# A change to a kernel

A Trainium2 kernel in raw Bass. Each change is traced through the code before it is run; then its result is given, and at the end why.

## The inputs

From the reference program:

~~~python
D_MODEL = 1024
BATCH = 1
SEQ = 512
DEPTH = 2
HEAD_DIM = 64
N_GROUP_HEADS = 4
GROUP_WIDTH = N_GROUP_HEADS * HEAD_DIM
N_MIXERS = 4
MIX_WIDTH = N_MIXERS * GROUP_WIDTH
ROPE_THETA = 500000.0
ROPE_FRACTION = 4
RMS_EPS = 1e-6
MOBA_BLOCK = 256
MOBA_TOPK = 3
MOBA_Q_CHUNK = 16
RWKV_DECAY_LORA = 64
RWKV_A_LORA = 64
RWKV_GATE_LORA = 128
RWKV_LN_EPS = 64e-5
RWKV_SPLITS = [GROUP_WIDTH, RWKV_DECAY_LORA, GROUP_WIDTH, GROUP_WIDTH, RWKV_A_LORA, RWKV_GATE_LORA]
RWKV_WIDTH = sum(RWKV_SPLITS)
SGU_CHUNK = 128
DIFF_QK_DIM = HEAD_DIM // 2
DIFF_Q_BLOCK = 128
DIFF_SUBLN_EPS = 1e-5
A_COLS = 3 * GROUP_WIDTH
B_COLS = RWKV_WIDTH
C_COLS = 2 * GROUP_WIDTH
D_COLS = 3 * GROUP_WIDTH
IN_WIDTH = A_COLS + B_COLS + C_COLS + D_COLS
N_EXPERT_GROUPS = 4
EXPERTS_PER_GROUP = 8
N_EXPERTS = N_EXPERT_GROUPS * EXPERTS_PER_GROUP
EXPERT_TOPK = 2
EXPERT_FF = D_MODEL // 2
MOE_ROW_BLOCK = 128
kernel_name = 'hybrid_moba_rwkv7_sgu_diffattn_hmoe'
~~~

The reference program's inputs, by name, type and shape:

~~~text
x: float32 [1, 512, 1024]
norm1_g: float32 [2, 1024]
w_in: float32 [2, 1024, 3072]
rwkv_mu: float32 [2, 1024]
rwkv_w0: float32 [2, 256]
rwkv_w2: float32 [2, 64, 256]
rwkv_a0: float32 [2, 256]
rwkv_a2: float32 [2, 64, 256]
rwkv_g2: float32 [2, 128, 256]
rwkv_kk: float32 [2, 256]
rwkv_ka: float32 [2, 256]
rwkv_rk: float32 [2, 4, 64]
rwkv_ln_g: float32 [2, 256]
rwkv_ln_b: float32 [2, 256]
sgu_ln_g: float32 [2, 256]
sgu_ln_b: float32 [2, 256]
sgu_w: float32 [2, 4, 128, 128]
sgu_b: float32 [2, 4, 128]
diff_lq1: float32 [2, 32]
diff_lk1: float32 [2, 32]
diff_lq2: float32 [2, 32]
diff_lk2: float32 [2, 32]
diff_subln_g: float32 [2, 64]
w_out: float32 [2, 1024, 1024]
norm2_g: float32 [2, 1024]
router_group_w: float32 [2, 1024, 4]
router_group_b: float32 [2, 4]
router_expert_w: float32 [2, 1024, 32]
router_expert_b: float32 [2, 32]
moe_w_gate: float32 [2, 32, 1024, 512]
moe_w_up: float32 [2, 32, 1024, 512]
moe_w_down: float32 [2, 32, 512, 1024]
final_g: float32 [1024]
~~~

## The kernel

This version passes the check below. Parts that the changes do not touch are left out, as marked.

~~~python
import math
from contextlib import ExitStack
import concourse.bass as bass
from concourse import mybir
import numpy as np
F32 = mybir.dt.float32
I32 = mybir.dt.int32
U8 = mybir.dt.uint8
ALU = mybir.AluOpType
ACT = mybir.ActivationFunctionType
AX = mybir.AxisListType
P = 128
SEQ, D, DEPTH = 512, 1024, 2
NT = SEQ // P
KD = D // P
HEADS, HD, GW = 4, 64, 256
NE, GROUPS, EPG, FF = 32, 4, 8, 512
KF = FF // P
CAP = 64
NOV = (2 * SEQ - NE) // CAP
ROWS = (NE + NOV) * CAP
ZB_N = 4
ZEROING = -(-(NE + NOV) // ZB_N) + -(-NOV // ZB_N)
NR = GROUPS + NE
BN = 512
NEG = -1.0e30
RMS_EPS, SUBLN_EPS, LN_EPS, RWKV_LN_EPS = 1e-6, 1e-5, 1e-5, 64e-5
LOG_DECAY = -math.exp(-0.5)
WARM = 24
UNITS_PER_STEP = [1] * 15 + [2, 1] * 3 + [1] * 12 + [0] * 2
LEVELS = [1, 2, 4, 8, 16, 32, 64]
def layout(fields):
    at, out = 0, {}
    for name, n in fields:
        out[name] = (at, n)
        at += n
    return out, at
CF, NCF = layout([("ident", P), ("causal", P), ("unit", 4 * P), ("head", P), ("ones", P),
                  ("cosA", NT * 8), ("sinA", NT * 8), ("cosD", NT * 4), ("sinD", NT * 4),
                  ("down4", GROUPS), ("down8", EPG), ("slot0", NE), ("hop", NE), ("blocks", NOV)])
PC, NPC = layout([("g1", KD), ("mu", 8), ("w0", 2), ("a0", 2), ("kk", 2), ("ka", 2), ("rk", 2),
                  ("lng", 2), ("lnb", 2), ("sgub", HEADS), ("g2", KD)])
PR, NPR = layout([("sgug", GW), ("sgub", GW), ("subln", HD), ("lq1", 32), ("lk1", 32), ("lq2", 32),
                  ("lk2", 32), ("lam", 1), ("oml", 1), ("rb", NR)])
def build(nc, x, w_in, w_out, pcol, prow, w2a2, g2, sguT, router, norm2_g, w_gate, w_up, w_down,
          final_g, cf, cm, out):
    ctx, of_layer = ExitStack(), ExitStack()
    with ctx:
        def sb(name, n, dt=F32):
            return ctx.enter_context(nc.sbuf_tensor(name, [P, n], dt))
        def view(t, lo, n, pat=None, **kw):
            v = t[:, lo:lo + n]
            return v.rearrange(pat, **kw) if pat else v
        sems = []
        def sem(name):
            sems.append(of_layer.enter_context(nc.semaphore(name)))
            return sems[-1]
        X = sb("X", NT * D)
        XNTb = sb("XNT", KD * SEQ)
        RING = sb("RING", 6 * 4096)
        TOK = sb("TOK", 4 * 2048)
        XSb = sb("XS", 8 * SEQ)
        SC = sb("SCAN", 4096)
# ... lines 64 to 67 left out
        OMU = sb("OMU", 8)
        OKA = sb("OKA", 2)
        RT = sb("ROUTER", KD * NR)
        SM = sb("SMALL", 300)
        IDX = sb("IDX", 8, I32)
        WT = sb("WT", 8)
        OVI = sb("OVI", NOV + 1, I32)
        PSALL = ctx.enter_context(nc.psum_tensor("banks", [P, 8 * BN], F32))
        PS = [PSALL[:, i * BN:(i + 1) * BN] for i in range(8)]
        def cst(name):
            lo, n = CF[name]
            return CFs[:, lo:lo + n]
        def pc(name, i):
            return PCs[:, PC[name][0] + i:PC[name][0] + i + 1]
        def pr(name):
            lo, n = PR[name]
            return PRs[:, lo:lo + n]
        X3 = X[:, :].rearrange("p (i d) -> p i d", i=NT)
        XNT = XNTb[:, :].rearrange("p (k t) -> p k t", k=KD)
        QKT = view(XNTb, 0, 2048, "p (j t) -> p j t", j=4)
        PB = view(XNTb, 2048, 2048, "p (b m t) -> p b m t", b=2, m=2)
        MT = view(XNTb, 0, 3072, "p (j t) -> p j t", j=6)
        SLOT = [RING[:, s * 4096:(s + 1) * 4096] for s in range(6)]
        SC0 = 3 * 4096
        XN = view(RING, SC0, 4096, "p (i d) -> p i d", i=NT)
        WORK = [view(RING, SC0 + 516 * i, 516) for i in range(7)]
        UB = view(RING, SC0, 4096, "p (u n) -> p u n", u=8)
        DB = view(RING, SC0 + 4096, 1024, "p (u n) -> p u n", u=8)
        EB = view(RING, SC0 + 5120, 1024, "p (u n) -> p u n", u=8)
        MB = view(RING, SC0 + 6144, 1024, "p (u n) -> p u n", u=8)
        FIN = [view(RING, SC0 + 6144 + 512 * i, 512) for i in range(2)]
        TT = view(RING, SC0 + 7168, 1536, "p (w m n) -> p w m n", w=3, m=4)
        ZB = view(RING, SC0 + 8704, 128)
        SA = view(RING, SC0 + 8832, 128)
        ST = view(RING, SC0 + 8960, 128)
        PT = view(RING, SC0 + 9088, 1024, "p (b t) -> p b t", b=2)
        Y = view(RING, SC0 + 10112, 1024, "p (c t) -> p c t", c=2)
        W2A2 = view(RING, SC0 + 11136, 256)
        G2 = view(RING, SC0 + 11392, 256)
        SGT = view(RING, SC0 + 11648, 512, "p (h t) -> p h t", h=HEADS)
        TK = [view(TOK, b * 2048, 2048, "p (i n) -> p i n", i=NT) for b in range(4)]
        QKV = {"A": TK[0], "D": TK[2]}
        BLOCK_TO = [TK[0], TK[1], TK[3], TK[2]]
        VAD, UV = TK[1], TK[3]
        XS = XSb[:, :].rearrange("p (g t) -> p g t", g=8)
        AR = view(SC, 0, 2048, "p (c m w t) -> p c m w t", c=2, m=4, w=2)
        BT = view(SC, 2048, 1024, "p (c t) -> p c t", c=2)
        KT = view(SC, 3072, 1024, "p (c t) -> p c t", c=2)
# ... lines 116 to 118 left out
        XR = view(TOK, 4096, 1024)
        XT = view(TOK, 6144, KD * P, "p (k s) -> p k s", k=KD)
        HS = view(XSb, 0, 256)
        HID = view(XSb, 256, 256)
        HT = view(XSb, 512, 256, "p (j s) -> p j s", j=2)
        YS = [view(XSb, 1280 + b * 512, 512) for b in range(2)]
        YG = [view(TOK, n * 1024, 1024) for n in range(8)]
        RW = view(XSb, 3328, 768)
        PICKS = view(XSb, 1024, (NT + 2) * NE)
        small_at = [0]
        def small(n):
            lo = small_at[0]
            small_at[0] += n
            assert small_at[0] <= 300
            return SM[:, lo:lo + n]
        ss1, rs1, ss2, rs2 = small(4), small(4), small(4), small(4)
        epend, enbeg, carry = small(8), small(8), small(8)
        nmx, sums, rsum = small(48), small(48), small(48)
        lamt, lamv = small(4), small(1)
        bnv, bns, srs = small(8), small(24), small(4)
        dss = small(16)
        xslots = nc.dram_tensor("x_slots", (ROWS, D), F32).ap()
        yslots = nc.dram_tensor("y_slots", (ROWS, D), F32).ap()
        xs_e = xslots.rearrange("(e s) d -> e s d", s=CAP)
        ys_e = yslots.rearrange("(e s) d -> e s d", s=CAP)
        def y_rows(e):
            return ys_e[bass.ds(e, 1)].rearrange("a s (n d) -> (a n) s d", n=2)
        xs_2 = xslots[0:NE * CAP].rearrange("(c s) d -> c s d", s=2 * CAP)
        wg_v = w_gate.rearrange("l e (p k) f -> (l e) p (k f)", p=P)
        wu_v = w_up.rearrange("l e (p k) f -> (l e) p (k f)", p=P)
        wd_v = w_down.rearrange("l e (k p) d -> (l e) p k d", p=P)
        const_in = ctx.enter_context(nc.semaphore("const_in"))
        x_in = ctx.enter_context(nc.semaphore("x_in"))
        first_norm = ctx.enter_context(nc.semaphore("first_norm"))
        slots_zeroed = ctx.enter_context(nc.semaphore("slots_zeroed"))
        zero_tile = ctx.enter_context(nc.semaphore("zero_tile"))
        masks_made = ctx.enter_context(nc.semaphore("masks_made"))
        scattered = ctx.enter_context(nc.semaphore("scattered"))
        gathered = [ctx.enter_context(nc.semaphore(f"gathered{n}")) for n in range(8)]
        with nc.Block() as block:
            @block.sync
            def _(sp):
                sp.dma_start(X3, x.rearrange("b (i p) d -> p (b i) d", p=P)).then_inc(x_in, 16)
                sp.dma_start(CFs[:, :], cf).then_inc(const_in, 16)
                sp.dma_start(SLOT[5][:, 0:14 * P], cm).then_inc(const_in, 16)
                sp.wait_ge(const_in, 32)
            @block.vector
            def _(dve):
                dve.wait_ge(const_in, 32)
                nc.vector.tensor_copy(CMs[:, :], SLOT[5][:, 0:14 * P]).then_inc(masks_made, 1)
                dve.wait_ge(first_norm, 4)
                nc.vector.tensor_scalar(rs1, ss1, 1.0 / D, RMS_EPS, ALU.mult, ALU.add).then_inc(first_norm, 1)
                dve.wait_ge(first_norm, 6)
                nc.vector.reciprocal(rs1, rs1).then_inc(first_norm, 1)
            @block.scalar
            def _(act):
                act.wait_ge(x_in, 16)
                for i in range(NT):
                    nc.scalar.activation(XNTb[:, i * D:(i + 1) * D], X3[:, i, :], ACT.Square,
                                         accum_out=ss1[:, i:i + 1]).then_inc(first_norm, 1)
                act.wait_ge(first_norm, 5)
                nc.scalar.activation(rs1, rs1, ACT.Sqrt).then_inc(first_norm, 1)
            @block.gpsimd
            def _(pool):
                nc.gpsimd.memset(XR, 0.0).then_inc(zero_tile, 1)
        params_in, pcol_in = sem("params_in"), sem("pcol_in")
        g2row_in = sem("g2row_in")
        slot_full = [sem(f"slot_full{s}") for s in range(6)]
        prep_done = sem("prep_done")
        n1_squares, n1_scaled = sem("n1_squares"), sem("n1_scaled")
        n1_turned = sem("n1_turned")
        n1_copied_a, n1_copied_v = sem("n1_copied_a"), sem("n1_copied_v")
        proj_ps, xs_scaled, xs_mixed, proj_copied = sem("proj_ps"), sem("xs_scaled"), sem("xs_mixed"), sem("proj_copied")
        lora_in = sem("lora_in")
        vec, gp, root_in, root_out = sem("vec"), sem("gp"), sem("root_in"), sem("root_out")
        cs_ready, exps_ready, scan_in, kk_sq = sem("cs_ready"), sem("exps_ready"), sem("scan_in"), sem("kk_sq")
        gelu_done, sgu_v, sgu_ps, sgu_w = sem("gelu_done"), sem("sgu_v"), sem("sgu_ps"), sem("sgu_w")
        roped = {m: sem(f"roped{m}") for m in "AD"}
        mix = {}
        for m in "AD":
            mix[m] = {n: sem(f"{n}{m}") for n in (
                "qk_ps", "qk_copied", "scores", "maxed", "exped", "probs", "pt_ps", "pt_copied", "o_ps", "o_done",
                "eye", "prod_ps", "prod_masked", "turn_ps", "turned", "m1_ps", "m1_copied",
                "de_ps", "de_merged", "z_ps", "z_copied", "sa_ps", "sa_copied", "y_ps", "y_copied", "s_ps", "s_done",
                "fin_in", "fin_ps", "fin_sq", "y_done") if (n, m) != ("probs", "A")}
        mixed_done, mt_ps, mt_a, mt_v = sem("mixed_done"), sem("mt_ps"), sem("mt_a"), sem("mt_v")
        res_ps, res_added = sem("res_ps"), sem("res_added")
        n2_squares, n2_scaled, n2_turned, n2_copied_a, n2_copied_v = (
            sem("n2_squares"), sem("n2_scaled"), sem("n2_turned"), sem("n2_copied_a"), sem("n2_copied_v"))
        logits, exp_in, exp_done, chosen, ranks, routed = sem("logits"), sem("exp_in"), sem("exp_done"), sem("chosen"), sem("ranks"), sem("routed")
        route_in, rt_scaled = sem("route_in"), sem("rt_scaled")
        xt_ps, xt_copied = sem("xt_ps"), sem("xt_copied")
        gate_ps, up_ps, gated, hidden = sem("gate_ps"), sem("up_ps"), sem("gated"), sem("hidden")
        ht_ps, ht_copied = sem("ht_ps"), sem("ht_copied")
        pe_passed = sem("pe_passed")
        y2_ps, y2_copied, y2_stored = sem("y2_ps"), sem("y2_copied"), [sem("y2_stored0"), sem("y2_stored1")]
        ov_in, ov_rows, ov_out, ov_st, ov_free, ov_end = (sem(f"ov_{n}") for n in ("in", "rows", "out", "st", "free", "end"))
        combined = sem("combined")
        rows_full, rows_sent = sem("rows_full"), sem("rows_sent")
        lam_in, sgu_done = sem("lam_in"), sem("sgu_done")
        PROJ = ([("b", g) for g in range(8)] + [("t", (0, 0))] + [("l", n) for n in range(6)]
                + [("n", c) for c in range(2)] + [("t", (0, i)) for i in range(1, NT)]
                + [("t", (b, i)) for b in range(1, 4) for i in range(NT)])
        LATE = PROJ.index(("t", (1, 1)))
        bank_of = [g % 8 if g < LATE else (0, 5)[g % 2] for g in range(len(PROJ))]
        def mixer_steps():
            steps = ([("P", q) for q in range(4)] + ["T"] + [("L", n) for n in range(1, 7)] + [(part, ch) for ch in range(4) for part in "ZBS"]
                     + ["F", "G"])
            rwkv = [(c, m, step) for c, m in ((0, "A"), (1, "D")) for step in steps]
            rwkv.remove((0, "A", "G"))
            units = [(m, u) for m in "AD" for u in range(18)]
            for g in range(LATE, len(PROJ)):
                yield "proj", (g,)
                for _ in range(4 if g == LATE else 1):
                    yield "rwkv", rwkv.pop(0)
                if PROJ[g] == ("t", (2, NT - 1)):
                    yield "sgu_in", ()
                if PROJ[g] == ("t", (3, 1)):
                    yield "sgu_out", ()
            for n, step in enumerate(rwkv):
                yield "rwkv", step
                for mu in [units.pop(0) for _ in range(UNITS_PER_STEP[n])]:
                    yield "attn", mu
        def run_mixers(**do):
            for kind, args in mixer_steps():
                if kind in do:
                    do[kind](*args)
        def copied(*group):
            return PROJ.index(group) - 7
        BLOCK_USED = [4, 8] + [PROJ.index(("t", (b, NT - 1))) + 1 for b in range(4)]
        MT_OF = {0: 0, 1: 1, 4: 2, 5: 3, 6: 4, 7: 5}
        unit_of = [(i, h) for i in range(NT) for h in range(HEADS)]
        with nc.Fori(0, DEPTH) as layer:
            with nc.Block() as block:
                @block.sync
                def _(sp):
                    one = bass.ds(layer, 1)
                    sp.dma_start(PCs[:, :], pcol[one].rearrange("a p n -> p (a n)")).then_inc(pcol_in, 16)
                    for n in range(6):
# ... lines 258 to 271 left out
                    def load(e, h, waits):
                        for m, v in enumerate((wg_v, wu_v, wd_v)):
                            s = (2 + 3 * h + m) % 6
                            sp.wait_ge(*waits[m])
                            src = v[bass.ds(layer * NE + e, 1)]
                            if m < 2:
                                sp.dma_start(SLOT[s], src.rearrange("a p n -> p (a n)")).then_inc(slot_full[s], 16)
                            else:
                                sp.dma_start(SLOT[s].rearrange("p (k d) -> p k d", k=KF),
                                             src.rearrange("a p k d -> p (a k) d")).then_inc(slot_full[s], 16)
# ... lines 282 to 284 left out
                    def load_rows(c):
                        sp.dma_start(XR, xs_2[bass.ds(c, 1)].rearrange("a s d -> s (a d)")).then_inc(rows_full, 16)
                    sp.wait_ge(rows_sent, 1)
                    load_rows(0)
                    with sp.Fori(1, NE // 2) as i:
                        sp.wait_ge(xt_ps, i)
                        load_rows(i)
                        for h in range(2):
                            e = 2 * i + h
                            load(e, h, [(gate_ps, e - 1), (up_ps, e - 1), (y2_ps, e - 1)])
                    sp.wait_ge(routed, 3)
                    nov = sp.value_load(OVI[0:1, NOV:NOV + 1], min_val=0, max_val=NOV)
                    sp.wait_ge(xt_ps, NE // 2)
                    sp.wait_ge(y2_ps, NE - 1)
                    sp.sem_inc(ov_free, 1)
                    with sp.If(nov > 0):
                        with sp.Fori(0, nov) as j:
                            e = sp.value_load(OVI[0:1, bass.ds(j, 1)], min_val=0, max_val=NE - 1)
                            w = layer * NE + e
                            sp.wait_ge(ov_free, j + 1)
                            sp.dma_start(XR[0:CAP, :], xs_e[bass.ds(j + NE, 1)].rearrange("a s d -> s (a d)")).then_inc(ov_rows, 16)
# ... lines 306 to 309 left out
                            sp.wait_ge(ov_out, j + 1)
                            sp.dma_start(y_rows(j + NE), YS[0]).then_inc(ov_st, 16)
                            sp.wait_ge(ov_st, 16 * (j + 1))
                            sp.sem_inc(ov_free, 1)
                    sp.sem_inc(ov_end, 1)
                @block.tensor
                def _(pe):
# ... lines 317 to 324 left out
                    def project(g):
# ... lines 326 to 352 left out
                        elif kind == "n":
                            pe.wait_ge(kk_sq, a + 1)
                            mm(bank[:, :], cst("head"), WORK[5 + a][:, 0:SEQ], start=True, stop=True).then_inc(proj_ps, 1)
                        else:
                            w, c = divmod(a, 2)
# ... lines 358 to 362 left out
                            if w == 0:
                                last = mm(bank[:, :], W2A2[0:64, cols], XS[0:64, 0, :], start=True, stop=True)
                            elif w == 1:
                                last = mm(bank[:, :], W2A2[64:128, cols], XS[64:128, 0, :], start=True, stop=True)
                            else:
                                pe.wait_ge(lora_in, 2)
                                last = mm(bank[:, :], G2[:, cols], XS[:, 5, :], start=True, stop=True)
                            last.then_inc(proj_ps, 1)
                    for g in range(LATE):
                        project(g)
                    def mix_positions():
                        pe.wait_ge(sgu_v, 1)
                        pe.wait_ge(sgu_w, 1)
                        for i in range(NT):
                            for h in range(HEADS):
                                last = mm(PS[6 + i // 2][:, (i % 2) * GW + h * HD:(i % 2) * GW + (h + 1) * HD],
                                          SGT[:, h, :], UV[:, i, GW + h * HD:GW + (h + 1) * HD], start=True, stop=True)
                        last.then_inc(sgu_ps, 1)
                    def rwkv(c, m, step):
# ... lines 382 to 385 left out
                        if step[0] == "P":
# ... lines 387 to 391 left out
                            for u in range(2 * step[1], 2 * step[1] + 2):
# ... lines 393 to 396 left out
                                ar = head(AR[:, c, ch, :, :], j).rearrange("p w t -> p (w t)")
                                mm(bank[:, 0:256], head(BT[:, c, t], j), ar, start=True, stop=True)
                                mm(bank[:, 256:512], head(KT[:, c, t], j), ar, start=True, stop=True).then_inc(s["prod_ps"], 1)
                            for j in range(2 if step[1] == 3 else 0):
                                for ch in range(4):
                                    last = mm(PS[3 + j][:, ch * P:(ch + 1) * P], head(AR[:, c, ch, 0, :], j),
                                              head(BT[:, c, ch * P:(ch + 1) * P], j), start=True, stop=True)
                                last.then_inc(s["prod_ps"], 1)
                        elif step == "T":
# ... lines 406 to 410 left out
                        elif step[0] == "L":
                            n = step[1]
                            for q in range(2):
# ... lines 414 to 418 left out
                                for w in range(4):
                                    u = 4 * q + w
                                    last = mm(PS[1 + q][:, w * P:(w + 1) * P], UB[:, u, 0:P], DB[:, u, :], start=True, stop=True)
                                last.then_inc(s["m1_ps"], 1)
                            for q in range(2):
                                pe.wait_ge(s["m1_copied"], 2 * (n - 1) + q + 1)
                                for side in range(2):
# ... lines 426 to 431 left out
                                    for w in range(4):
                                        u = 4 * q + w
                                        if side == 0:
                                            last = mm(PS[3][:, w * P:(w + 1) * P], EB[:, u, :], MB[:, u, :], start=True, stop=True)
                                        else:
                                            last = mm(PS[4][:, w * P:(w + 1) * P], MB[:, u, :], EB[:, u, :], start=True, stop=True)
                                    last.then_inc(s["de_ps"], 1)
                        elif step[0] == "Z":
# ... lines 440 to 446 left out
                            if ch:
                                last = mm(PS[1][:, 0:P], AR[:, c, ch, 0, :], ST, start=False, stop=True)
                            last.then_inc(s["z_ps"], 1)
                        elif step[0] == "B":
                            ch = step[1]
                            pe.wait_ge(s["z_copied"], ch + 1)
                            for j in range(2):
                                last = mm(PS[2][:, hc(j)], EB[:, 2 * ch + j, :], ZB[:, hc(j)], start=True, stop=True)
                            last.then_inc(s["sa_ps"], 1)
                        elif step[0] == "S":
                            ch = step[1]
                            pe.wait_ge(s["sa_copied"], ch + 1)
                            if ch < 3:
                                mm(PS[4][:, 0:P], TT[:, 0, ch, :], SA, start=True, stop=False)
                                last = mm(PS[4][:, 0:P], TT[:, 1, ch, :], TT[:, 2, ch, :], start=False, stop=True)
                                last.then_inc(s["s_ps"], 1)
                            if ch:
                                pe.wait_ge(s["y_copied"], ch)
                            for j in range(2):
                                u, o = 2 * ch + j, PS[3][j * HD:(j + 1) * HD, 0:P]
                                mm(o, SA[:, hc(j)], UB[:, u, 128:256], start=True, stop=False)
                                last = mm(o, v(ch, j), UB[:, u, 384:512], start=False, stop=(ch == 0))
                            if ch:
                                last = mm(PS[3][:, 0:P], ST, AR[:, c, ch, 1, :], start=False, stop=True)
                            last.then_inc(s["y_ps"], 1)
                        elif step == "F":
                            pe.wait_ge(s["y_copied"], 4)
                            mm(PS[1][:, :], cst("head"), Y[:, c, :], start=True, stop=True).then_inc(s["fin_ps"], 1)
                            pe.wait_ge(s["fin_in"], 1)
                            mm(PS[2][:, :], cst("head"), FIN[0], start=True, stop=True).then_inc(s["fin_ps"], 1)
                            pe.wait_ge(s["fin_sq"], 1)
                            mm(PS[3][:, :], cst("head"), FIN[1], start=True, stop=True).then_inc(s["fin_ps"], 1)
                    def attn(m, u):
                        s, nm = mix[m], 2 if m == "D" else 1
# ... lines 481 to 491 left out
                        if u < 16:
                            i, h = unit_of[u]
                            w = (i + 1) * P
                            for a in range(nm):
# ... lines 496 to 502 left out
                                bank = PS[5 + n % 2]
                                mm(bank[:, 0:w], QKT[rows, h // 2, i * P:w], QKT[rows, 2 + h // 2, 0:w], start=True, stop=False)
                                mm(bank[:, i * P:w], ident, cst("causal"), start=False, stop=True).then_inc(s["scores"], 1)
                        if 1 <= u <= 16:
                            i, h = unit_of[u - 1]
# ... lines 508 to 527 left out
                    def turn_outputs(j, bank, src, t):
                        for i in range(NT):
                            last = tr(PS[bank][:, i * P:(i + 1) * P], src[:, i, t * P:(t + 1) * P], ident)
                        last.then_inc(mt_ps, 1)
# ... lines 532 to 535 left out
                    def turn_x(i):
                        pe.wait_ge(res_added, 5 + i)
                        if i >= 2:
                            pe.wait_ge(n2_copied_a, i - 1)
                            pe.wait_ge(n2_copied_v, i - 1)
                        for k in range(KD):
                            last = tr(PS[2 * (i % 2) + k // 4][:, (k % 4) * P:(k % 4 + 1) * P], X3[:, i, k * P:(k + 1) * P], ident)
                        last.then_inc(n2_turned, 1)
                    def route_logits(i):
                        rw = RT[:, :].rearrange("p (k n) -> p k n", k=KD)
                        pe.wait_ge(n2_copied_a, i + 1)
                        pe.wait_ge(n2_copied_v, i + 1)
                        pe.wait_ge(rt_scaled, 1)
                        for k in range(KD):
                            last = mm(PS[4][:, i * NR:(i + 1) * NR], X2T[:, i, k, :], rw[:, k, :], start=(k == 0), stop=(k == KD - 1))
                        last.then_inc(logits, 1)
# ... lines 552 to 578 left out
                    for b in range(NT):
                        lo = b + 1 if b else 0
                        mm(PS[2][:, lo * NE:(NT + 1) * NE], cst("ones"), PICKS[:, (lo - b) * NE:(NT + 1 - b) * NE], start=(b == 0), stop=False)
                    mm(PS[2][:, 0:(NT + 1) * NE], before_me, PICKS[:, NE:], start=False, stop=True).then_inc(ranks, 1)
                    for n in range(WARM):
                        mm(PS[5][:, :], ident, XNT[:, n % KD, :], start=True, stop=True)
                    def turn_rows(n, done):
                        rows = XR[0:n, :].rearrange("s (p k) -> s p k", k=KD)
                        for k in range(KD):
                            last = tr(PS[k // 4][:, (k % 4) * P:(k % 4) * P + n], rows[:, :, k], ident[0:n, 0:n])
                        last.then_inc(done, 1)
                    def gate_or_up(w, bank, h):
                        w = w.rearrange("p (k n) -> p k n", k=KD)
                        for k in range(KD):
                            for f in range(2):
                                last = mm(bank[f * CAP:(f + 1) * CAP, 0:256], XT[:, k, h * CAP:(h + 1) * CAP], w[:, k, f * 256:(f + 1) * 256],
                                          start=(k == 0), stop=(k == KD - 1))
                        return last
                    def turn_hidden(done):
                        for j in range(2):
                            last = tr(PS[4][:, j * P:(j + 1) * P], HID[:, j * P:(j + 1) * P], ident)
                        last.then_inc(done, 1)
                    def down(w):
                        w = w.rearrange("p (k d) -> p k d", k=KF)
                        for k in range(KF):
                            f, j = divmod(k, 2)
                            for n in range(2):
                                last = mm(PS[5][n * CAP:(n + 1) * CAP, :], HT[:, j, f * CAP:(f + 1) * CAP], w[:, k, n * BN:(n + 1) * BN],
                                          start=(k == 0), stop=(k == KF - 1))
                        return last
                    full0 = (3, 3, 2, 0, 0, 0)
                    def weights(m, i, h):
                        slot = (2 + 3 * h + m) % 6
                        pe.wait_ge(slot_full[slot], 16 * (i + full0[slot] + 1))
                        return SLOT[slot]
                    def expert(i, h, last=False):
                        e = 2 * i + h
                        if h == 0:
                            pe.wait_ge(xt_copied, i + 1)
                        gate_or_up(weights(0, i, h), PS[2], h).then_inc(gate_ps, 1)
                        gate_or_up(weights(1, i, h), PS[3], h).then_inc(up_ps, 1)
                        if h == 1 and not last:
                            pe.wait_ge(rows_full, 16 * (i + 2))
                            pe.sem_inc(pe_passed, 1)
                            turn_rows(P, xt_ps)
                        pe.wait_ge(hidden, e + 1)
                        turn_hidden(ht_ps)
                        pe.wait_ge(y2_copied, e + 1)
                        pe.wait_ge(ht_copied, e + 1)
                        down(weights(2, i, h)).then_inc(y2_ps, 1)
                    pe.wait_ge(route_in, 1)
                    pe.wait_ge(rows_full, 16)
                    turn_rows(P, xt_ps)
                    with pe.Fori(0, NE // 2 - 1) as i:
                        for h in range(2):
                            expert(i, h)
                    expert(NE // 2 - 1, 0)
                    expert(NE // 2 - 1, 1, last=True)
                    nov = pe.value_load(OVI[0:1, NOV:NOV + 1], min_val=0, max_val=NOV)
                    with pe.If(nov > 0):
                        pe.wait_ge(y2_copied, NE + 1)
                        with pe.Fori(0, nov) as j:
                            pe.wait_ge(ov_rows, 16 * (j + 1))
                            pe.sem_inc(pe_passed, 1)
                            turn_rows(CAP, xt_ps)
                            pe.wait_ge(xt_copied, NE // 2 + 1 + j)
# ... lines 645 to 649 left out
                            pe.wait_ge(ht_copied, NE + 1 + j)
                            down(SLOT[4]).then_inc(y2_ps, 1)
                    pe.nop()
                @block.scalar
                def _(act):
                    ac = nc.scalar.activation
                    roots = [0]
                    def root(t):
                        roots[0] += 1
                        act.wait_ge(root_in, roots[0])
                        ac(t, t, ACT.Sqrt).then_inc(root_out, 1)
# ... lines 661 to 666 left out
                    for g in range(8):
                        act.wait_ge(proj_ps, g + 1)
                        ac(XS[:, g, :], PS[g][:, :], ACT.Copy, scale=OMU[:, g:g + 1]).then_inc(xs_scaled, 1)
                        if g == 0:
                            with act.If(layer < 1):
                                act.wait_ge(zero_tile, 1)
                                for rows, first in ((xs_e, 0), (ys_e, NE)):
                                    for e in range(first, NE + NOV, ZB_N):
                                        n = min(ZB_N, NE + NOV - e)
                                        act.dma_start(rows[e:e + n, :, :].rearrange("e s d -> s e d"),
# ... lines 677 to 702 left out
                    def decays(c):
                        act.wait_ge(cs_ready, c + 1)
                        if c:
                            act.wait_ge(scan_in, 1)
                        ac(WORK[4], WORK[0], ACT.Exp).then_inc(exps_ready, 1)
                        ac(WORK[2], WORK[0], ACT.Exp, scale=-1.0).then_inc(exps_ready, 1)
# ... lines 709 to 714 left out
                    def gelus():
                        act.wait_ge(lam_in, 1)
                        ac(lamt[:, 0:2], lamt[:, 0:2], ACT.Exp).then_inc(lam_in, 1)
                        act.wait_ge(proj_copied, copied("t", (2, NT - 1)))
                        for t in range(2):
                            ac(UV[:, 2 * t:2 * t + 2, :], UV[:, 2 * t:2 * t + 2, :], ACT.Gelu).then_inc(gelu_done, 1)
                        root(srs)
# ... lines 722 to 771 left out
                                act.wait_ge(s["o_ps"], u - 2)
                            ac(PT[:, (u - 1) % 2, 0:w], PS[7][:, 0:w], ACT.Copy).then_inc(s["pt_copied"], 1)
                    run_mixers(proj=take, rwkv=rwkv, attn=attn, sgu_in=gelus)
                    for j in range(4):
                        act.wait_ge(mt_ps, j + 1)
                        ac(MT[:, j, :], PS[1 + j][:, :], ACT.Copy).then_inc(mt_a, 1)
                    root(dss)
                    def copy_x(i):
                        act.wait_ge(n2_turned, i + 1)
                        ac(X2T[:, i, 0:4, :].rearrange("p k t -> p (k t)"), PS[2 * (i % 2)][:, :], ACT.Copy).then_inc(n2_copied_a, 1)
                    for i in range(NT):
                        act.wait_ge(res_added, 5 + i)
                        ac(TOK[:, i * D:(i + 1) * D], X3[:, i, :], ACT.Square, accum_out=ss2[:, i:i + 1]).then_inc(n2_squares, 1)
                        if i:
                            copy_x(i - 1)
                        root(rs2[:, i:i + 1])
                    copy_x(NT - 1)
                    act.wait_ge(exp_in, 1)
                    ac(RW[:, 640:640 + 16], RW[:, 640:640 + 16], ACT.Exp).then_inc(exp_done, 1)
                    act.wait_ge(exp_in, 2)
                    ac(RW[:, 656:660], RW[:, 656:660], ACT.Exp).then_inc(exp_done, 1)
                    with act.Fori(0, NE // 2) as i:
                        for h in range(2):
                            e = 2 * i + h
                            act.wait_ge(gate_ps, e + 1)
                            ac(HS, PS[2][:, 0:256], ACT.Silu).then_inc(gated, 1)
                            act.wait_ge(y2_copied, e + 2)
                            act.dma_start(y_rows(e), YS[h]).then_inc(y2_stored[h], 16)
                    nov = act.value_load(OVI[0:1, NOV:NOV + 1], min_val=0, max_val=NOV)
                    with act.If(nov > 0):
                        with act.Fori(0, nov) as j:
                            act.wait_ge(gate_ps, NE + 1 + j)
                            ac(HS, PS[2][:, 0:256], ACT.Silu).then_inc(gated, 1)
                    for i in range(NT):
                        act.wait_ge(combined, 2 * i + 2)
                        ac(XNTb[:, i * D:(i + 1) * D], X3[:, i, :], ACT.Square, accum_out=ss1[:, i:i + 1]).then_inc(n1_squares, 1)
                    root(rs1)
                @block.vector
                def _(dve):
                    V = nc.vector
                    count, roots = [0], [0]
                    def link(ins):
                        count[0] += 1
                        ins.then_inc(vec, 1)
                        dve.wait_ge(vec, count[0])
                    def root(out, ss, scale, eps):
                        V.tensor_scalar(out, ss, scale, eps, ALU.mult, ALU.add).then_inc(root_in, 1)
                        roots[0] += 1
                        dve.wait_ge(root_out, roots[0])
                    def rstd(out, ss, scale, eps):
                        root(out, ss, scale, eps)
                        link(V.reciprocal(out, out))
                    for i in range(NT):
                        V.tensor_scalar(XN[:, i, :], X3[:, i, :], rs1[:, i:i + 1], None, ALU.mult).then_inc(n1_scaled, 1)
# ... lines 826 to 888 left out
                    def gate_u():
                        dve.wait_ge(sgu_ps, 1)
                        for h in range(HEADS):
                            for t in range(2):
                                ps = PS[6 + t][:, :].rearrange("p (i n) -> p i n", i=2)[:, :, h * HD:(h + 1) * HD]
                                u = UV[:, 2 * t:2 * t + 2, h * HD:(h + 1) * HD]
                                link(V.scalar_tensor_tensor(u, ps, pc("sgub", h), u, ALU.add, ALU.mult))
                        dve.sem_inc(sgu_done, 1)
                    def finish(c, m, part):
                        y = Y[:, c, :]
# ... lines 899 to 907 left out
                        else:
                            link(V.tensor_tensor(y, y, XS[:, (0, 5)[c], :], ALU.mult))
                            dve.sem_inc(mix[m]["y_done"], 1)
                    def rwkv(c, m, step):
                        s = mix[m]
# ... lines 913 to 954 left out
                        elif step == "F":
# ... lines 956 to 965 left out
                            root(FIN[1], PS[3][:, :], 1.0 / HD, RWKV_LN_EPS)
                            dve.sem_inc(s["fin_in"], 1)
                        elif step == "G":
                            for part in range(5):
                                finish(c, m, part)
                    def attn(m, u):
# ... lines 972 to 985 left out
                        if u < 16:
                            i, h = unit_of[u]
                            w = (i + 1) * P
                            for a in range(nm):
                                n = nm * u + a
                                dve.wait_ge(s["scores"], n + 1)
                                V.tensor_reduce(nmx[:, base + n:base + n + 1], PS[5 + n % 2][:, 0:w], AX.X, ALU.max, negate=True).then_inc(s["maxed"], 1)
                        if u >= 2:
                            n = u - 2
# ... lines 995 to 1013 left out
                    for i in range(NT):
                        link(V.tensor_tensor(o[:, i], o[:, i], pr("subln")[:, None, :].to_broadcast([P, HEADS, HD]), ALU.mult))
                    dve.sem_inc(mixed_done, 1)
                    for j in range(4, 6):
                        dve.wait_ge(mt_ps, j + 1)
                        V.tensor_copy(MT[:, j, :], PS[1 + j][:, :]).then_inc(mt_v, 1)
                    def copy_x(i):
                        dve.wait_ge(n2_turned, i + 1)
                        V.tensor_copy(X2T[:, i, 4:8, :].rearrange("p k t -> p (k t)"), PS[2 * (i % 2) + 1][:, :]).then_inc(n2_copied_v, 1)
                    def scale_x(i):
                        V.scalar_tensor_tensor(XN2[:, i, :], X3[:, i, :], rs2[:, i:i + 1], G2ROW, ALU.mult, ALU.mult).then_inc(n2_scaled, 1)
# ... lines 1025 to 1044 left out
                    L = rv(0, NT * NR).rearrange("p (i n) -> p i n", i=NT)
# ... lines 1046 to 1048 left out
                    def first_max(vals, n, down, top, hot):
                        t3 = top[:, :, None]
                        wide = [P, NT, n]
                        link(V.tensor_reduce(top, vals, AX.X, ALU.max))
                        link(V.tensor_tensor(hot, vals, t3.to_broadcast(wide), ALU.is_equal))
                        link(V.tensor_tensor(hot, hot, down[:, None, :].to_broadcast(wide), ALU.mult))
                        link(V.tensor_reduce(rv(760, 4), hot, AX.X, ALU.max))
                        link(V.tensor_tensor(hot, hot, rv(760, 4)[:, :, None].to_broadcast(wide), ALU.is_equal))
# ... lines 1057 to 1097 left out
                    wide = [P, NT, NE]
                    link(V.tensor_scalar(sl, rk, CAP - 0.5, None, ALU.is_ge))
                    link(V.tensor_tensor(sl, sl, hop[:, None, :].to_broadcast(wide), ALU.mult))
                    link(V.tensor_tensor(sl, sl, rk, ALU.add))
                    link(V.tensor_tensor(sl, sl, cst("slot0")[:, None, :].to_broadcast(wide), ALU.add))
                    for j, o in enumerate((rv(396, 128), rv(164, 128))):
                        link(V.tensor_tensor(o, o, rv(0, 128), ALU.mult))
                        link(V.tensor_reduce(rv(144 + 4 * j, 4), o.rearrange("p (i e) -> p i e", i=NT), AX.X, ALU.add))
                        V.tensor_copy(IDX[:, 4 * j:4 * j + 4], rv(144 + 4 * j, 4)).then_inc(routed, 1)
                    dve.sem_inc(route_in, 1)
                    cmp = XSb[:, 0:NOV * NE].rearrange("p (b e) -> p b e", b=NOV)
                    link(V.tensor_tensor(cmp, ends[:, None, :].to_broadcast([P, NOV, NE]),
                                         cst("blocks")[:, :, None].to_broadcast([P, NOV, NE]), ALU.is_le))
                    link(V.tensor_reduce(rv(620, NOV), cmp, AX.X, ALU.add))
                    link(V.tensor_copy(OVI[:, 0:NOV], rv(620, NOV)))
                    link(V.tensor_copy(OVI[:, NOV:NOV + 1], ends[:, NE - 1:NE]))
                    dve.sem_inc(routed, 1)
                    def copy_rows(n, done):
                        V.tensor_copy(XT[:, :, 0:n], PSALL[:, 0:2 * BN].rearrange("p (k s) -> p k s", k=KD)[:, :, 0:n]).then_inc(done, 1)
                    def hide(done):
                        V.tensor_tensor(HID, HS, PS[3][:, 0:256], ALU.mult).then_inc(done, 1)
                    def copy_hidden(done):
                        V.tensor_copy(HT.rearrange("p j s -> p (j s)"), PS[4][:, 0:256]).then_inc(done, 1)
                    dve.wait_ge(xt_ps, 1)
                    copy_rows(P, xt_copied)
                    dve.sem_inc(y2_copied, 1)
                    for h in range(2):
                        dve.sem_inc(y2_stored[h], 16)
                    def expert(i, h, last=False):
                        e = 2 * i + h
                        dve.wait_ge(gated, e + 1)
                        dve.wait_ge(up_ps, e + 1)
                        hide(hidden)
                        dve.wait_ge(ht_ps, e + 1)
                        copy_hidden(ht_copied)
                        if h == 1 and not last:
                            dve.wait_ge(xt_ps, i + 2)
                            copy_rows(P, xt_copied)
                        dve.wait_ge(y2_ps, e + 1)
                        dve.wait_ge(y2_stored[h], 16 * (i + 1))
                        V.tensor_copy(YS[h], PS[5][:, :]).then_inc(y2_copied, 1)
                    with dve.Fori(0, NE // 2 - 1) as i:
                        for h in range(2):
                            expert(i, h)
                    expert(NE // 2 - 1, 0)
                    expert(NE // 2 - 1, 1, last=True)
                    nov = dve.value_load(OVI[0:1, NOV:NOV + 1], min_val=0, max_val=NOV)
                    with dve.If(nov > 0):
                        dve.wait_ge(y2_stored[0], 16 * (NE // 2 + 1))
                        with dve.Fori(0, nov) as j:
                            dve.wait_ge(xt_ps, NE // 2 + 1 + j)
                            copy_rows(CAP, xt_copied)
                            dve.wait_ge(gated, NE + 1 + j)
                            dve.wait_ge(up_ps, NE + 1 + j)
                            hide(hidden)
                            dve.wait_ge(ht_ps, NE + 1 + j)
                            copy_hidden(ht_copied)
                            dve.wait_ge(y2_ps, NE + 1 + j)
                            V.tensor_copy(YS[0], PS[5][:, :]).then_inc(ov_out, 1)
                    for n in range(8):
                        i, j = divmod(n, 2)
                        dve.wait_ge(gathered[n], 16 * (layer + 1))
                        ins = V.scalar_tensor_tensor(X3[:, i, :], YG[n], WT[:, n:n + 1], X3[:, i, :], ALU.mult, ALU.add)
                        ins.then_inc(combined, 1)
                        dve.wait_ge(combined, n + 1)
                    dve.wait_ge(n1_squares, 4)
                    rstd(rs1, ss1, 1.0 / D, RMS_EPS)
                @block.gpsimd
                def _(pool):
                    G = nc.gpsimd
                    done = [0]
                    def link(ins):
                        done[0] += 1
                        ins.then_inc(gp, 1)
                        pool.wait_ge(gp, done[0])
                    def rope(m, scratch, heads, half):
                        t = QKV[m].rearrange("p i (g n) -> p i g n", g=heads)
                        a1, a2 = t[:, :, :, 0:half], t[:, :, :, half:2 * half]
                        shp = [P, NT, heads, half]
                        cos, sin = (cst(f + m).rearrange("p (i n) -> p i n", i=NT)[:, :, None, :].to_broadcast(shp) for f in ("cos", "sin"))
                        w = [view(RING, scratch + q * 256, 256, "p (i g n) -> p i g n", i=NT, g=heads) for q in range(4)]
                        G.tensor_tensor(w[0], a1, cos, ALU.mult)
                        G.tensor_tensor(w[1], a2, sin, ALU.mult)
                        G.tensor_tensor(w[2], a2, cos, ALU.mult)
                        link(G.tensor_tensor(w[3], a1, sin, ALU.mult))
                        G.tensor_tensor(a1, w[0], w[1], ALU.subtract).then_inc(roped[m], 1)
                        G.tensor_tensor(a2, w[2], w[3], ALU.add).then_inc(roped[m], 1)
                    pool.wait_ge(proj_copied, copied("t", (0, NT - 1)))
                    rope("A", SC0 + 10112, 8, 8)
                    eye = cst("ident")[:, None, :].to_broadcast([P, 8, P])
                    for buf in (DB, EB):
                        G.tensor_copy(buf, eye).then_inc(mix["A"]["eye"], 1)
                    pool.wait_ge(proj_copied, copied("t", (3, NT - 1)))
                    pool.wait_ge(sgu_ps, 1)
                    rope("D", SC0 + 11136, 16, 4)
                    pool.wait_ge(mix["A"]["y_ps"], 4)
                    for buf in (DB, EB):
                        G.tensor_copy(buf, eye).then_inc(mix["D"]["eye"], 1)
                    pool.wait_ge(n2_scaled, 4)
                    pool.wait_ge(slots_zeroed, 16 * ZEROING)
                    for n in range(8):
                        j, i = divmod(n, NT)
                        pool.wait_ge(routed, j + 1)
                        pool.indirect_dma_start(xslots[:, :], bass.IndirectOffsetOnAxis(ap=IDX[:, 4 * j + i:4 * j + i + 1], axis=0),
                                                XN2[:, i, :], None).then_inc(scattered, 16)
                    pool.wait_ge(scattered, 128 * (layer + 1))
                    pool.sem_inc(rows_sent, 1)
                    for h in range(2):
                        pool.wait_ge(y2_stored[h], 16 * (NE // 2 + 1))
                    pool.wait_ge(xt_copied, NE // 2)
                    pool.wait_ge(ov_end, 1)
                    for n in range(8):
                        i, j = divmod(n, 2)
                        pool.indirect_dma_start(YG[n], None, yslots[:, :],
                                                bass.IndirectOffsetOnAxis(ap=IDX[:, 4 * j + i:4 * j + i + 1], axis=0)).then_inc(gathered[n], 16)
            lo, hi = min(s.num for s in sems), max(s.num for s in sems)
            nc.all_engine_barrier(sems_to_clear=range(lo, hi + 1))
        of_layer.close()
        fin_in, fin_done, fin_out = (ctx.enter_context(nc.semaphore(n)) for n in ("fin_g", "fin_done", "fin_out"))
        OUTB = view(TOK, 0, 4096, "p (i d) -> p i d", i=NT)
        with nc.Block() as block:
            @block.sync
            def _(sp):
                sp.dma_start(G2ROW, final_g.rearrange("(a n) -> a n", a=1).to_broadcast([P, D])).then_inc(fin_in, 16)
                for i in range(NT):
                    sp.wait_ge(fin_done, i + 1)
                    sp.dma_start(out[0, i * P:(i + 1) * P, :], OUTB[:, i, :]).then_inc(fin_out, 16)
                sp.wait_ge(fin_out, 16 * NT)
            @block.vector
            def _(dve):
                dve.wait_ge(fin_in, 16)
                for i in range(NT):
                    nc.vector.scalar_tensor_tensor(OUTB[:, i, :], X3[:, i, :], rs1[:, i:i + 1], G2ROW, ALU.mult, ALU.mult).then_inc(fin_done, 1)
def constants():
    t = np.arange(P)
    cf = np.zeros((P, NCF), np.float32)
    def put(name, a):
        lo, n = CF[name]
        cf[:, lo:lo + n] = a
    before, upto = t[:, None] < t[None, :], t[:, None] <= t[None, :]
# ... lines 1238 to 1259 left out
def kernel(x, norm1_g, w_in, rwkv_mu, rwkv_w0, rwkv_w2, rwkv_a0, rwkv_a2, rwkv_g2, rwkv_kk, rwkv_ka, rwkv_rk,
           rwkv_ln_g, rwkv_ln_b, sgu_ln_g, sgu_ln_b, sgu_w, sgu_b, diff_lq1, diff_lk1, diff_lq2, diff_lk2,
           diff_subln_g, w_out, norm2_g, router_group_w, router_group_b, router_expert_w, router_expert_b,
           moe_w_gate, moe_w_up, moe_w_down, final_g):
    import concourse.bacc as bacc
    from concourse.bass_utils import run_bass_kernel_spmd
    L = DEPTH
# ... lines 1267 to 1275 left out
    def slots(w, cols):
        parts = [np.asarray(w)[:, :, c].reshape(L, KD, P, len(c)).transpose(0, 2, 1, 3).reshape(L, P, -1) for c in cols]
        return np.ascontiguousarray(np.stack(parts, 1))
    def per_channel(a, n):
        return np.asarray(a).reshape(L, n, P).transpose(0, 2, 1)
# ... lines 1281 to 1298 left out
    arrays = {k: np.ascontiguousarray(v) for k, v in arrays.items()}
    nc = bacc.Bacc("TRN2", target_bir_lowering=False, num_devices=1)
    args = [nc.dram_tensor(f"in_{k}", a.shape, mybir.dt.from_np(a.dtype), kind="ExternalInput").ap() for k, a in arrays.items()]
    out = nc.dram_tensor("out_dram", (1, SEQ, D), F32, kind="ExternalOutput").ap()
# ... lines 1303 to 1306 left out
~~~

## The check

Each version is built for the chip and then run in the instruction-level simulator with its race detector on. The run must end, and the outputs must be finite and agree with the reference within bounds. A version can fail by a data race, a semaphore race, a deadlock, NaN or inf, wrong values, a read of memory that it has not written, or a refusal by the build. The simulator fills memory that was never written with NaN and refuses most reads of bytes that still belong to an earlier tile.

## Change 1, to the kernel above

~~~diff
--- before.py
+++ after.py
@@ -154,6 +154,7 @@
         zero_tile = ctx.enter_context(nc.semaphore("zero_tile"))
         masks_made = ctx.enter_context(nc.semaphore("masks_made"))
         scattered = ctx.enter_context(nc.semaphore("scattered"))
+        y2_stored = [ctx.enter_context(nc.semaphore(f"y2_stored{h}")) for h in range(2)]
         gathered = [ctx.enter_context(nc.semaphore(f"gathered{n}")) for n in range(8)]
         with nc.Block() as block:
             @block.sync
@@ -211,7 +212,7 @@
         gate_ps, up_ps, gated, hidden = sem("gate_ps"), sem("up_ps"), sem("gated"), sem("hidden")
         ht_ps, ht_copied = sem("ht_ps"), sem("ht_copied")
         pe_passed = sem("pe_passed")
-        y2_ps, y2_copied, y2_stored = sem("y2_ps"), sem("y2_copied"), [sem("y2_stored0"), sem("y2_stored1")]
+        y2_ps, y2_copied = sem("y2_ps"), sem("y2_copied")
         ov_in, ov_rows, ov_out, ov_st, ov_free, ov_end = (sem(f"ov_{n}") for n in ("in", "rows", "out", "st", "free", "end"))
         combined = sem("combined")
         rows_full, rows_sent = sem("rows_full"), sem("rows_sent")
@@ -795,8 +796,6 @@
                             e = 2 * i + h
                             act.wait_ge(gate_ps, e + 1)
                             ac(HS, PS[2][:, 0:256], ACT.Silu).then_inc(gated, 1)
-                            act.wait_ge(y2_copied, e + 2)
-                            act.dma_start(y_rows(e), YS[h]).then_inc(y2_stored[h], 16)
                     nov = act.value_load(OVI[0:1, NOV:NOV + 1], min_val=0, max_val=NOV)
                     with act.If(nov > 0):
                         with act.Fori(0, nov) as j:
@@ -1121,9 +1120,7 @@
                     dve.wait_ge(xt_ps, 1)
                     copy_rows(P, xt_copied)
                     dve.sem_inc(y2_copied, 1)
-                    for h in range(2):
-                        dve.sem_inc(y2_stored[h], 16)
-                    def expert(i, h, last=False):
+                    def expert(i, h, first=False, last=False):
                         e = 2 * i + h
                         dve.wait_ge(gated, e + 1)
                         dve.wait_ge(up_ps, e + 1)
@@ -1134,16 +1131,20 @@
                             dve.wait_ge(xt_ps, i + 2)
                             copy_rows(P, xt_copied)
                         dve.wait_ge(y2_ps, e + 1)
-                        dve.wait_ge(y2_stored[h], 16 * (i + 1))
+                        if not first:
+                            dve.wait_ge(y2_stored[h], 8 * NE * layer + 16 * i)
                         V.tensor_copy(YS[h], PS[5][:, :]).then_inc(y2_copied, 1)
-                    with dve.Fori(0, NE // 2 - 1) as i:
+                    for h in range(2):
+                        expert(0, h, first=True)
+                    with dve.Fori(1, NE // 2 - 1) as i:
                         for h in range(2):
                             expert(i, h)
                     expert(NE // 2 - 1, 0)
                     expert(NE // 2 - 1, 1, last=True)
                     nov = dve.value_load(OVI[0:1, NOV:NOV + 1], min_val=0, max_val=NOV)
                     with dve.If(nov > 0):
-                        dve.wait_ge(y2_stored[0], 16 * (NE // 2 + 1))
+                        dve.wait_ge(y2_stored[0], 8 * NE * (layer + 1))
+                        dve.sem_inc(pe_passed, 1)
                         with dve.Fori(0, nov) as j:
                             dve.wait_ge(xt_ps, NE // 2 + 1 + j)
                             copy_rows(CAP, xt_copied)
@@ -1202,8 +1203,13 @@
                                                 XN2[:, i, :], None).then_inc(scattered, 16)
                     pool.wait_ge(scattered, 128 * (layer + 1))
                     pool.sem_inc(rows_sent, 1)
+                    with pool.Fori(0, NE // 2) as i:
+                        for h in range(2):
+                            pool.wait_ge(y2_copied, 2 * i + h + 2)
+                            pool.dma_start(y_rows(2 * i + h), YS[h]).then_inc(y2_stored[h], 16)
                     for h in range(2):
-                        pool.wait_ge(y2_stored[h], 16 * (NE // 2 + 1))
+                        pool.wait_ge(y2_stored[h], 8 * NE * (layer + 1))
+                    pool.sem_inc(pe_passed, 1)
                     pool.wait_ge(xt_copied, NE // 2)
                     pool.wait_ge(ov_end, 1)
                     for n in range(8):
~~~

### Trace

1. Hunks in order.
 - `y2_stored` becomes two semaphores of `ctx`, allocated before the layer loop; the pair from `sem(...)` goes.
 - ScalarE loses `act.wait_ge(y2_copied, e + 2)` and the store of `YS[h]`.
 - VectorE loses its two priming `sem_inc(y2_stored[h], 16)`; `expert` gains `first`; its wait becomes `8 * NE * layer + 16 * i`; trip 0 is peeled and the loop runs from 1.
 - The overflow branch waits for `8 * NE * (layer + 1)` and increments `pe_passed`.
 - Pool gains a 16-trip loop of two stores each, new final waits and an increment of `pe_passed`.

2. Lifetime of `y2_stored`. The per-layer clear covers `range(lo, hi + 1)` over `sems`. The pair is no longer appended to `sems` and is allocated beside `scattered` and `gathered`, before the first `sem(...)`. Could its numbers fall inside the range? In order of allocation they lie outside it, as for `scattered`, which is waited cumulatively with `128 * (layer + 1)`. So the values carry over, and the new thresholds must be cumulative.

3. Counts. NE = 32, so each h gets 16 stores of 16 per layer: 256 = 8 * NE.
 - Layer 0, i=0: no wait. i=1: 16, meaning store 0 has landed. i=7: 112, seven stores. i=15: 240, fifteen stores. Final: 256.
 - Layer 1, i=1: 256 + 16 = 272; i=15: 496; final 512.
 The old counts carried one extra 16 for the priming, for instance `16 * (NE // 2 + 1)`; both priming and extra are gone together. The count closes exactly.

4. Can one wait be met by the wrong increments? The Trainium skill's DMA page warns that two DMAs in flight on one semaphore can fill each other's count. Store i of slot h is issued after `pool.wait_ge(y2_copied, 2 * i + h + 2)`, hence after VectorE's copy i, which follows VectorE's wait for all of store i-1. At most one store per semaphore is in flight. For i=0 of layer 1, Pool itself waited for 256 before the layer barrier. No mixing of increments is possible.

5. `y2_copied` on Pool. VectorE increments once before the experts, then once per copy. Copy e brings it to e+2. Pool's first trip waits for 2 and 3, the middle trip i=7 for 16 and 17, the last for 32 and 33. Total is 33 = NE + 1, so every wait is met. Only VectorE increments it, in order.

6. Removed ScalarE wait: what did it protect? Silu e+1 overwrites `HS`, which `hide` for e reads. Formerly `y2_copied >= e+2` implied `hide` was over. Now the only guard is `act.wait_ge(gate_ps, e + 2)` for e+1. PE issues gate e+1 after expert e's `pe.wait_ge(hidden, e + 1)`, and `hidden` is incremented by that very `hide`. So gate_ps at e+2 implies the read of `HS` ended. The case e=31 to overflow Silu at NE+1 depends on an overflow gate matmul after the last expert's hidden wait in PE program order; its unseen lines 645 to 649 increment the gate. The next gate matmul on `PS[2]` also follows `hidden`, which follows `gated`, so PE and ScalarE do not meet in that bank.

7. ScalarE's `value_load(OVI...)` lost the earlier wait too. Are the bytes written? VectorE's linked writes to OVI precede `copy_rows(P, xt_copied)`; PE's first gate waits for `xt_copied`; ScalarE's Silu waits for `gate_ps`. Even if the load ran ahead of the last Silus, a depth-8 FIFO queue leaves it long after the first. That ordering holds.

8. First writes to `YS[h]` without a wait. YS occupies XSb 1280 to 2304. PICKS is 1024 + 6*32 = 1216, cmp ends at 15*32 = 480, HT at 768, RW starts at 3328: none of these four overlaps it. The old first wait was met by VectorE's own increment, so it ordered nothing across engines. From the previous layer, the regular stores are awaited by Pool and the overflow stores by SP's `ov_st` before the barrier. Nothing remains to read the old bytes.

9. Overflow. VectorE waits for 256 * (layer + 1) on slot 0 before the loop rewrites `YS[0]`. All sixteen slot-0 stores are then finished. SP's store reads after `ov_out`, and `ov_free` gates the next trip. This matches the new counts.

10. The gather. Pool's `indirect_dma_start` reads yslots after both slot waits reach 256 * (layer + 1) and after `ov_end`. All regular rows have landed by a full semaphore, which is the ordering the skill's DMA page demands even for one queue. YG covers TOK, including XR and XT; the last down's store implies the matmuls reading XT ended, and `xt_copied` 16 covers XR. Unchanged.

11. Deadlock? Pool reaches its loop after `rows_sent`, which SP needs before any rows arrive. VectorE copy e waits only for store e-2, which Pool issues after copy e-2. Pool's later waits come after all stores. SP's overflow waits on no semaphore that Pool increments. VectorE's overflow wait needs stores 0 to 30 by even e, all issued without overflow progress. No cycle appears.

12. `pe_passed` is now incremented by PE, VectorE and Pool. Does any wait read it? No printed line waits on it; partly left-out blocks cannot be checked. As a sink it harms nothing, and it belongs to `sems`, cleared behind the barrier.

13. Legality of the new store. It is a plain SBUF to DRAM copy, fp32 both sides, `[128, 512]` to `(2, 64, 512)`, the operands ScalarE used. Pool may issue plain DMAs through SWDGE; 128 rows of 2 KiB are modest for the descriptor ring. The register-valued DRAM offset was in use on ScalarE and SP; the Trainium skill does not say it is barred on Pool. After the Fori, `i` is rebound by `divmod(n, 2)`, so no register leaks into the gather. `expert(0, h, first=True)` takes plain integers, and `last=True` is passed by keyword.

14. Weighing. No fault found. The riskiest new access is Silu's overwrite of `HS` with the old wait gone; `pe.wait_ge(hidden, e + 1)` ahead of the next gate closes it. Next is VectorE's overwrite of `YS[h]`, closed by `8 * NE * layer + 16 * i`. Residual doubt lies in `pe_passed` having three incrementers and in the builder's handling of the Pool store. The forecast is a pass.

Verdict before the run: it passes the check (chance of passing: 84 in 100).

### Result

The version passed the check. It also gave the right result on a Trainium2 chip.

## Why change 1 passed

A near version deadlocked:

~~~text
DeadlockException: Deadlock detected!
simulate(): machine quiescent with 11 timeline(s) still parked — deadlock:
  The program has branches, so an instruction said to be still to come may never run.
  Core 0: PL is stuck at I-3964 (DMACopy, kernel.py:1207): it waits for descriptor-ring space: Sem241 is 112 and must be >= 368.
  Core 0: SP is stuck at I-239 (DMACopy, kernel.py:280): y2_ps (Sem238) is 18 and must be >= 19. PE I-1972 (Matmult, kernel.py:606) adds 1 on each pass of its loop, and PE is stuck in that loop at I-1960; 4 more instructions would add to it.
[cut]
~~~

From that version to this one:

~~~diff
--- before.py
+++ after.py
@@ -155,4 +155,5 @@
         masks_made = ctx.enter_context(nc.semaphore("masks_made"))
         scattered = ctx.enter_context(nc.semaphore("scattered"))
+        y2_stored = [ctx.enter_context(nc.semaphore(f"y2_stored{h}")) for h in range(2)]
         gathered = [ctx.enter_context(nc.semaphore(f"gathered{n}")) for n in range(8)]
         with nc.Block() as block:
@@ -212,5 +213,5 @@
         ht_ps, ht_copied = sem("ht_ps"), sem("ht_copied")
         pe_passed = sem("pe_passed")
-        y2_ps, y2_copied, y2_stored = sem("y2_ps"), sem("y2_copied"), [sem("y2_stored0"), sem("y2_stored1")]
+        y2_ps, y2_copied = sem("y2_ps"), sem("y2_copied")
         ov_in, ov_rows, ov_out, ov_st, ov_free, ov_end = (sem(f"ov_{n}") for n in ("in", "rows", "out", "st", "free", "end"))
         combined = sem("combined")
@@ -1132,5 +1133,5 @@
                         dve.wait_ge(y2_ps, e + 1)
                         if not first:
-                            dve.wait_ge(y2_stored[h], 16 * i)
+                            dve.wait_ge(y2_stored[h], 8 * NE * layer + 16 * i)
                         V.tensor_copy(YS[h], PS[5][:, :]).then_inc(y2_copied, 1)
                     for h in range(2):
@@ -1143,5 +1144,6 @@
                     nov = dve.value_load(OVI[0:1, NOV:NOV + 1], min_val=0, max_val=NOV)
                     with dve.If(nov > 0):
-                        dve.wait_ge(y2_stored[0], 16 * (NE // 2))
+                        dve.wait_ge(y2_stored[0], 8 * NE * (layer + 1))
+                        dve.sem_inc(pe_passed, 1)
                         with dve.Fori(0, nov) as j:
                             dve.wait_ge(xt_ps, NE // 2 + 1 + j)
@@ -1207,5 +1209,6 @@
                             pool.dma_start(y_rows(2 * i + h), YS[h]).then_inc(y2_stored[h], 16)
                     for h in range(2):
-                        pool.wait_ge(y2_stored[h], 16 * (NE // 2))
+                        pool.wait_ge(y2_stored[h], 8 * NE * (layer + 1))
+                    pool.sem_inc(pe_passed, 1)
                     pool.wait_ge(xt_copied, NE // 2)
                     pool.wait_ge(ov_end, 1)
~~~

Moving the expert stores to Pool puts them on the software descriptor ring, and Pool can have to wait for ring space before issuing more. The near version shows the break: Pool, at a DMACopy, "waits for descriptor-ring space: Sem241 is 112 and must be >= 368". `y2_ps` is Sem238, so by allocation order Sem241 is likely `y2_stored[1]`.

The numbers fit. 112 is seven stores of 16; 368 is 256 + 112, where 256 is one layer's sixteen stores. The space wait counts completions over both layers, but the near version created the pair with `sem(...)`, so the end-of-layer clear returned it to zero. In layer 1 the seven stores had landed, yet 368 was out of reach. `y2_ps` at 18 places Pool, likely, at the store of e=15: the down of e=17 needs copy 16, hence store 14. VectorE's copy 17 then lacks store 15, and PE and SP stop behind it.

The passing version allocates the pair from `ctx`, outside `sems`, like `scattered` and `gathered`. Seven layer-1 stores then make 368. `8 * NE * layer + 16 * i` and `8 * NE * (layer + 1)` keep the explicit waits in step.

The rule is read from the message and its numbers; the skill pages place the SWDGE rings in an SBUF carveout and list too many descriptors for it as a cause of hangs, but describe no ring-space wait. The near version on a chip: not run.

The trace in hindsight. The forecast was right. Steps 2 and 3 decided it: the pair escapes the clear, and the thresholds 16, 272, 496 and 512 recount correctly. But they explain only the explicit waits; the ring-space wait, which makes the lifetime matter, was missed.

One clause of step 13 is unsupported and misleads: "128 rows of 2 KiB are modest for the descriptor ring". It weighs a single store, while over the layers Pool does wait for ring space, with threshold 368 in the near run. Step 11 searched for cycles without that wait, so its deadlock check was incomplete.

Step 2 rested on a guess about number allocation, step 6 partly on left-out overflow lines. The result settles the doubts about `pe_passed` and the Pool store for this run.

To carry over. When DMAs move onto the Pool queue inside a layer loop, check whether their completion semaphore is cleared per layer: ring-space waits can count across layers, and keeping the semaphore and every explicit threshold cumulative cures that.
